# A change to a kernel

A Trainium2 kernel in raw Bass. Each change is traced through the code before it is run; then its result is given, and at the end why.

## The inputs

From the reference program:

~~~python
D_MODEL = 1024
BATCH = 1
SEQ = 512
DEPTH = 1
DEC_BATCH = 8
DEC_SEQ = 8
PAST_LEN = 4096
PAGE_SIZE = 128
D_MIX = D_MODEL
DN_HEADS = 4
DN_DK = 128
DN_DV = 128
DN_QK = DN_HEADS * DN_DK
DN_V = DN_HEADS * DN_DV
DN_CONV = 4
DN_CHUNK = 64
QKV_DIM = 2 * DN_QK + DN_V
SG_GROUPS = 4
SG_CH = (D_MIX - DN_V) // SG_GROUPS
SG_WIDTH = SG_GROUPS * SG_CH
SG_CHUNK = 128
P_IN = QKV_DIM + DN_V + 2 * DN_HEADS + 2 * SG_WIDTH
MEM_LEN = 256
MEM_HEADS = 4
MEM_HD = D_MODEL // MEM_HEADS
PEER_HEADS = 8
PEER_NKEYS = 128
PEER_NEXP = PEER_NKEYS * PEER_NKEYS
PEER_DKEY = 128
PEER_TOPK = 16
PEER_BLOCK = 128
EPS = 1e-6
kernel_name = 'hymba_deltanet_sgu_peer_step'
F32 = jnp.float32
~~~

The reference program's inputs, by name, type and shape:

~~~text
x_prompt: float32 [1, 512, 1024]
x_sample: float32 [8, 8, 1024]
state_delta: float32 [1, 8, 4, 128, 128]
state_conv: float32 [1, 8, 3, 1536]
cache_mem_k: float32 [1, 8, 256, 4, 256]
cache_mem_v: float32 [1, 8, 256, 4, 256]
mem_prompt: float32 [1, 256, 1024]
w_in: float32 [1, 1024, 3080]
conv_w: float32 [1, 4, 1536]
a_log: float32 [1, 4]
dt_bias: float32 [1, 4]
o_norm_g: float32 [1, 128]
sg_ln_g: float32 [1, 4, 128]
sg_ln_b: float32 [1, 4, 128]
sg_w: float32 [1, 4, 128, 128]
sg_b: float32 [1, 4, 128]
w_out: float32 [1, 1024, 1024]
norm_mix_g: float32 [1, 1024]
norm_mem_g: float32 [1, 1024]
mem_norm_g: float32 [1, 1024]
w_mq: float32 [1, 1024, 1024]
w_mk: float32 [1, 1024, 1024]
w_mv: float32 [1, 1024, 1024]
w_mo: float32 [1, 1024, 1024]
norm_ffn_g: float32 [1, 1024]
peer_wq: float32 [1, 1024, 1024]
peer_keys: float32 [1, 8, 2, 128, 64]
peer_u: float32 [1, 16384, 1024]
peer_v: float32 [1, 16384, 1024]
final_norm_g: float32 [1024]
~~~

## The kernel

This version passes the check below. Parts that the changes do not touch are left out, as marked.

~~~python
from contextlib import ExitStack
import numpy as np
import concourse.bass as bass
from concourse import mybir
F32 = mybir.dt.float32
F32R = mybir.dt.float32r
BF16 = mybir.dt.bfloat16
U32 = mybir.dt.uint32
ALU = mybir.AluOpType
ACT = mybir.ActivationFunctionType
AX = mybir.AxisListType.X
P = 128
D = 1024
KT = D // P
# ... lines 15 to 25 left out
NKEY = 128
PH = 8
TOPK = 16
# ... lines 29 to 42 left out
def constant_table():
    t = np.zeros((P, C_N), np.float32)
    s = np.arange(P)[:, None]
    c = np.arange(P)[None, :]
# ... lines 47 to 58 left out
    t[:, C_ROWB:C_ROWB + NB] = s // DS == np.arange(NB)[None, :]
    t[:, C_COLB:C_COLB + NB * NS] = (np.arange(NS)[None, :] // DS == np.arange(NB)[:, None]).reshape(1, -1)
# ... lines 61 to 72 left out
        self.eng, self.sem, self.n = eng, sem, 0
# ... lines 74 to 87 left out
def norm_root(act, cst, ps, n, rstd, sums, roots, bank=0):
    act.wait_ge(sums, 1)
    act.activation(rstd[:, 0:n].rearrange("p (a n) -> p a n", a=2), ps[:, bank:bank + 2, 0:n // 2], ACT.Sqrt,
                   bias=cst[:, C_EPS:C_EPS + 1], scale=1.0 / D).then_inc(roots, 1)
# ... lines 92 to 108 left out
class SplitTiles:
    def __init__(self, nc, ctx, sem, name, first=None):
        sb = lambda n, s, dt=F32: ctx.enter_context(nc.sbuf_tensor(name + n, s, dt))
# ... lines 112 to 115 left out
        else:
            self.hi, self.lo = ([nc.alloc_sbuf_tensor_at(name + n, [P, KT, P], F32R, offset=first + i * 4 * D)[:, :, :]]
                                for i, n in enumerate(("w_hi0", "w_lo0")))
        self.loaded = [sem(f"{name}w_loaded{i}") for i in range(3)]
        self.high, self.low, self.used = sem(name + "w_high"), sem(name + "w_low"), sem(name + "w_used")
# ... lines 121 to 123 left out
    def load(self, sp, m, src):
        if m >= 3:
            sp.wait_ge(self.low, m - 2)
        sp.dma_start(self.raw[:, m % 3], src).then_inc(self.loaded[m % 3], 16)
    def split_high(self, act, m):
        act.wait_ge(self.loaded[m % 3], 16 * (m // 3 + 1))
        if m >= 2:
            act.wait_ge(self.used, m - 1)
        act.copy(self.hi[m % 2], self.raw[:, m % 3]).then_inc(self.high, 1)
    def split_low(self, pool, m):
        pool.wait_ge(self.high, m + 1)
        if m >= 2:
            pool.wait_ge(self.used, m - 1)
        pool.tensor_tensor(self.lo[m % 2], self.raw[:, m % 3], self.hi[m % 2].bitcast(F32), ALU.subtract
                           ).then_inc(self.low, 1)
    def products(self, pe, m, ps, slot, xhi, xlo, chunks=WHOLE, parts=None):
        pe.wait_ge(self.low, m + 1)
# ... lines 141 to 148 left out
def split_input_high(act, x, xhi, ready, high):
    for k in range(KT):
        act.wait_ge(ready, k + 1)
        act.copy(xhi[:, k, :], x[:, k, 0:xhi.shape[2]]).then_inc(high, 1)
def split_input_low(dve, x, xhi, xlo, high, low, k):
    dve.wait_ge(high, k + 1)
    dve.tensor_tensor(xlo[:, k, :], x[:, k, 0:xhi.shape[2]], xhi[:, k, :].bitcast(F32), ALU.subtract
                      ).then_inc(low, 1)
def mixer_inputs(nc, io, sem, hT, cst, gains, rows, ps, cT, zT, vv, gate):
    with ExitStack() as ctx:
        def sb(name, shape, dt=F32):
            return ctx.enter_context(nc.sbuf_tensor("in_" + name, shape, dt))
# ... lines 161 to 173 left out
        h_loaded, loaded = [sem(f"in_h_loaded{i}") for i in range(2)], sem("in_loaded")
        cst_loaded, gains_loaded = sem("in_cst_loaded"), sem("in_gains_loaded")
        squares, sums, roots, normed = sem("in_squares"), sem("in_sums"), sem("in_roots"), sem("in_normed")
        high, low = sem("in_high"), sem("in_low")
# ... lines 178 to 199 left out
        def _(sp):
# ... lines 201 to 208 left out
            sp.dma_start(wab[:, :, :], w_in[:, :, 2048:2056]).then_inc(loaded, 16)
            sp.dma_start(cw[:, :, :], io["conv_w"]).then_inc(loaded, 16)
            sp.dma_start(stc[:, :, :, :], io["state_conv"]).then_inc(loaded, 16)
            sp.dma_start(rows[:, :], io["rows"].partition_broadcast(P)).then_inc(loaded, 16)
# ... lines 213 to 225 left out
        def _(pe):
            pe.wait_ge(cst_loaded, 16)
            norm_sums(pe, cst, nT, ps, NT, squares, sums)
            for i, (kind, x) in enumerate(ITEMS):
# ... lines 230 to 232 left out
                if kind == "ab":
                    pe.wait_ge(loaded, 64)
# ... lines 235 to 239 left out
                elif kind == "tile":
                    tiles.products(pe, x, ps, slot, nhi, nlo, parts=low if x == 0 else None)
# ... lines 242 to 254 left out
        def _(act):
# ... lines 256 to 264 left out
            split_input_high(act, nT, nhi, normed, high)
            act.wait_ge(zeroed, 1)
            act.wait_ge(loaded, 64)
# ... lines 268 to 273 left out
            for i, (kind, x) in enumerate(ITEMS):
# ... lines 275 to 282 left out
                if kind == "ab":
                    act.copy(gate[:, 0:4, :], ps[:, s, 0:32].rearrange("p (i c) -> p i c", c=8))
                    act.copy(gate[0:NS, 4, :], ps[0:NS, s, 32:40]).then_inc(taken, 1)
# ... lines 286 to 290 left out
                elif kind == "turn":
                    for a, (t0, n) in enumerate(TILES[2 * x:2 * x + 2]):
                        ins = act.copy(vv[0:n, 2 * x + a, :], ps[0:n, s + a, :])
                    ins.then_inc(taken, 1)
                elif x < QKV_TILES:
                    act.wait_ge(edges, x + 1)
                    act.copy(pre[:, x % 2, 3:3 + HALF], ps[:, s, 0:HALF])
                    act.copy(pre[:, x % 2, 3 + HALF:3 + SEQ], ps[:, s + 1, 0:SEQ - HALF])
                    act.copy(pre[:, x % 2, 3 + SEQ:].rearrange("p (b t) -> p b t", t=3 + DS)[:, :, 3:],
# ... lines 300 to 320 left out
        def _(dve):
# ... lines 322 to 328 left out
            norm_scale(dve, chain, gains, G_MIX, hT, NT, rstd[:, 0], nT, roots, normed,
                       lambda k: split_input_low(dve, nT, nhi, nlo, high, low, k))
            dve.wait_ge(loaded, 64)
# ... lines 332 to 361 left out
            for m in range(8):
# ... lines 363 to 370 left out
                elif m == 4:
                    chain.after(dve.tensor_tensor(v3, v3, last(st[:, 0, :].unsqueeze(2), P), ALU.subtract))
# ... lines 373 to 391 left out
def mixer_core(nc, io, sem, cst, gains, rows, ps, cT, zT, vv, gate, tiles, stored):
    NTILE = len(TILES)
    with ExitStack() as ctx:
        def sb(name, shape, dt=F32):
            return ctx.enter_context(nc.sbuf_tensor("dl_" + name, shape, dt))
# ... lines 397 to 422 left out
        S = sb("S", [P, 2, H, P])
        loaded, wS_zero, wS_loaded, states = (sem("dl_loaded"), sem("dl_wS_zero"), sem("dl_wS_loaded"),
# ... lines 425 to 456 left out
        def _(sp):
            sp.dma_start(wT[:, :, :], io["sg_wT"].rearrange("g s t -> s g t")).then_inc(loaded, 16)
# ... lines 459 to 698 left out
        def _(act):
            def exps_1(i):
# ... lines 701 to 704 left out
                act.copy(cols[0:n, i, :], ps[0:n, 2, 0:8])
# ... lines 706 to 719 left out
            for j, (l, i) in enumerate(STEPS):
# ... lines 721 to 726 left out
                act.copy(X[0:n, j % 2, :, 0:n], ps[0:n, j % 2, 0:H * n].rearrange("p (h n) -> p h n", h=H)
                         ).then_inc(x_out, 1)
            def take_values(i):
# ... lines 730 to 732 left out
                act.copy(vn[:, i % 2, :, :], ps[:, 1, 0:512].rearrange("p (h v) -> p h v", h=H)).then_inc(vn_ready, 1)
            def take_output(i):
                act.wait_ge(o_mm, i + 1)
                act.copy(cT[:, 8:12, i * P:i * P + P], ps[:, 2, 0:H * P].rearrange("p (h n) -> p h n", h=H)
# ... lines 737 to 761 left out
            act.copy(vns, ps[0:NS, 4, 0:512].rearrange("p (h v) -> p h v", h=H)).then_inc(vns_ready, 1)
# ... lines 763 to 769 left out
            act.copy(cT[:, 8:12, SEQ:NT], ps[:, 5, 0:H * NS].rearrange("p (h n) -> p h n", h=H)).then_inc(os_out, 1)
# ... lines 771 to 778 left out
        def _(dve):
            chain = Chain(dve, dve_seq)
            hn = lambda bank, n, p=P: ps[0:p, bank, 0:H * n].rearrange("p (h n) -> p h n", h=H)
            def decays(i):
                n = TILES[i][1]
                dve.wait_ge(act_a, i + 1)
                for h in range(H):
                    dve.tensor_scalar(dec[i % 2][0:n, h, 0:n], ps[0:n, 7 * (i % 2), h * n:h * n + n],
                                      cols[0:n, i, h:h + 1], 0.0, ALU.subtract, ALU.min)
                dve.tensor_tensor(ecols[0:n, i, 1, :], cols[0:n, i, 4:8], cols[0:n, i, 0:4], ALU.subtract
# ... lines 789 to 821 left out
            dve.wait_ge(loaded, 16)
# ... lines 823 to 826 left out
            for j, (l, i) in enumerate(STEPS):
                n = TILES[i][1]
                if l == 0:
                    dve.wait_ge(x_mm, j + 1)
                    one = over(ident[0:n, 0:n], 1, H)
                    dve.tensor_tensor(Dm[i][0:n, :, 0:n], one, hn(j % 2, n, n), ALU.subtract)
                    dve.tensor_tensor(Em[0:n, i, :, 0:n], one, Mb[0:n, j % 3, :, 0:n], ALU.subtract
# ... lines 834 to 837 left out
                if not final(j):
                    dve.tensor_tensor(Dm[i][0:n, :, 0:n], Dm[i][0:n, :, 0:n], hn(2 + j % 2, n, n), ALU.subtract)
                dve.tensor_tensor(Em[0:n, i, :, 0:n], Em[0:n, i, :, 0:n], hn(4 + j % 2, n, n),
                                  ALU.subtract).then_inc(de_done, 1)
# ... lines 842 to 856 left out
            def remainder(i):
# ... lines 858 to 863 left out
                dve.tensor_tensor(R[:, :, :], bv[:, i], t3, ALU.subtract).then_inc(r_ready, 1)
# ... lines 865 to 880 left out
            def sample_remainder():
# ... lines 882 to 885 left out
                dve.tensor_tensor(Rs, bv[0:NS, 4], t3, ALU.subtract).then_inc(rs_ready, 1)
# ... lines 887 to 929 left out
def mixer_output(nc, io, sem, hT, ps, cT, tiles, stored):
    with ExitStack() as ctx:
# ... lines 932 to 934 left out
        high, low, added = sem("ou_high"), sem("ou_low"), sem("ou_added")
# ... lines 936 to 947 left out
        def _(act):
            for k in range(KT):
                act.copy(ohi[:, k, :], cT[:, 8 + k, :]).then_inc(high, 1)
# ... lines 951 to 955 left out
        def _(pe):
            for m in range(KT):
                if m >= 4:
                    pe.wait_ge(added, m - 3)
                tiles.products(pe, m, ps, m % 4, ohi, olo, parts=None if m else low)
        @block.vector
        def _(dve):
            for k in range(KT):
                dve.wait_ge(high, k + 1)
                dve.tensor_tensor(olo[:, k, :], cT[:, 8 + k, :], ohi[:, k, :].bitcast(F32), ALU.subtract
                                  ).then_inc(low, 1)
# ... lines 967 to 969 left out
def memory_attention(nc, io, sem, hT, cst, gains, ps):
# ... lines 971 to 976 left out
    with ExitStack() as ctx:
        def sb(name, shape, dt=F32):
            return ctx.enter_context(nc.sbuf_tensor("at_" + name, shape, dt))
# ... lines 980 to 984 left out
        mv = sb("mv", [P, 2, D])
# ... lines 986 to 1002 left out
        high, low = sem("at_high"), sem("at_low")
# ... lines 1004 to 1052 left out
        def _(pe):
# ... lines 1054 to 1069 left out
            for m in range(MEMORY, QUERY):
# ... lines 1071 to 1076 left out
                tiles.products(pe, m, ps, m % 4, nhi, nlo, parts=low if m == MEMORY else None)
# ... lines 1078 to 1110 left out
            def mix(i):
# ... lines 1112 to 1122 left out
                for b in range(NB):
# ... lines 1124 to 1127 left out
                    for h in range(4):
                        for m in range(2):
                            mm = pe.matmul(ps[0:NS, 4 + h // 2, (h % 2) * 256:(h % 2 + 1) * 256],
                                           qm[:, b % 2, 2 * h + m], vc[:, m * D + h * 256:m * D + (h + 1) * 256],
# ... lines 1132 to 1161 left out
        def _(act):
# ... lines 1163 to 1169 left out
            for m in range(QUERY):
                tiles.split_high(act, m + 2)
                act.wait_ge(tiles.used, m + 1)
                if m < MEMORY:
                    dst = mkT if m < KT else mvT
                    act.copy(dst[:, m % KT], ps[:, m % 4, 0:MEM]).then_inc(taken, 1)
                else:
                    act.copy(in2(qT[:, m - MEMORY]), pair(ps, m, NT)).then_inc(taken, 1)
                if m < KT:
                    act.activation(qT[:, m, :], hT[:, m, :], ACT.Square).then_inc(squares, 1)
                elif m < MEMORY:
                    if m == KT:
                        norm_root(act, cst, ps, NT, rstd, sums, roots, 4)
                    elif KT + 2 <= m < KT + 6:
                        for k in range(2 * (m - KT - 2), 2 * (m - KT - 1)):
                            act.wait_ge(normed, k + 1)
                            act.copy(nhi[:, k, :], qT[:, k, :]).then_inc(high, 1)
            def turn_out(i):
# ... lines 1188 to 1191 left out
                act.copy(probT[:, i % 2, :, 0:n].rearrange("p (a j) n -> p a j n", a=2),
                         ps[:, 2:4, :].rearrange("p a (j n) -> p a j n", j=4)[:, :, :, 0:n]).then_inc(turned_out, 1)
            def mix_high(i):
                t0, n = TILES[i]
                bank = 4 if i < LAST else 6
                if i == LAST:
                    act.wait_ge(cache_used, 2 * NB)
                    act.copy(mixed_s.rearrange("p (a n) -> p a n", a=2), ps[0:NS, 4:6, :]).then_inc(sample_out, 1)
                act.wait_ge(mixed, i + 1)
                act.copy(nhi[:, :, t0:t0 + n].rearrange("p (a j) n -> p a j n", a=2),
# ... lines 1202 to 1225 left out
        def _(dve):
# ... lines 1227 to 1236 left out
            for k in range(KT):
                split_input_low(dve, qT, nhi, nlo, high, low, k)
# ... lines 1239 to 1242 left out
            def mix_low(i):
# ... lines 1244 to 1247 left out
                dve.tensor_tensor(view(nlo), ps[:, bank:bank + 2, :].rearrange("p a (j n) -> p a j n", j=4)[:, :, :, 0:n],
                                  view(nhi).bitcast(F32), ALU.subtract).then_inc(mixed_low, 1)
# ... lines 1250 to 1283 left out
ND = 384
DT = ND // P
G0 = ND
NG = 2 * P
X0 = NT - NG
PICKS = PH * TOPK
SPICKS = PICKS // 2
NPICK = PICKS + SPICKS
LOWEST = -3.0e38
class Gather:
    FIXED = 5
    SLOTS = 7
    def __init__(self, nc, ctx, sem, hT):
        sb = lambda n, s, dt=F32: ctx.enter_context(nc.sbuf_tensor("ga_" + n, s, dt))
        self.ring = sb("ring", [P, self.FIXED, 2 * D])
        h_flat = hT[:, :, :].rearrange("p k n -> p (k n)")
        self.slots = [self.ring[:, i] for i in range(self.FIXED)] + \
                     [h_flat[:, i * 2 * D:(i + 1) * 2 * D] for i in range(self.SLOTS - self.FIXED)]
        self.flat = self.ring[:, :, :].rearrange("p a b -> p (a b)")
        self.x = sb("x", [P, 2, D])
        self.idx = sb("idx", [P, NPICK], U32)
# ... lines 1305 to 1311 left out
    def u(self, n):
        return self.slots[n % self.SLOTS][:, 0:D]
    def v(self, n):
        return self.slots[n % self.SLOTS][:, D:2 * D]
# ... lines 1316 to 1331 left out
    def add(self, dve, n, acc):
# ... lines 1333 to 1335 left out
        if n == PICKS:
# ... lines 1337 to 1344 left out
class Found:
    def __init__(self, nc, ctx, sem):
        place = ctx.enter_context(nc.sbuf_tensor("found", [P, 2, 16 * DT + 24, TOPK], F32))
        self.place = place[:, :, :, :].rearrange("p q r a -> p (q r a)")
        self.best = place[:, 0]
        self.where = place[:, 1].bitcast(U32)
# ... lines 1351 to 1381 left out
def peer_scores(nc, io, sem, hT, cst, gains, ps, xhi, xlo, scores, gather, found, early):
    with ExitStack() as ctx:
        def sb(name, shape, dt=F32):
            return ctx.enter_context(nc.sbuf_tensor("ps_" + name, shape, dt))
# ... lines 1386 to 1389 left out
        qS = gather.x[:, 1, :].rearrange("p (h t) -> p h t", h=PH)
        rstd = gather.x[:, 0, 0:NT]
        tiles = SplitTiles(nc, ctx, sem, "ps_")
        kbd = sb("kbd", [P, PH, 2 * NKEY])
        roots, normed = sem("ps_roots"), sem("ps_normed")
        taken, low, g_high, g_low = sem("ps_taken"), sem("ps_low"), sem("ps_g_high"), sem("ps_g_low")
        keys_zero, keys_loaded = sem("ps_keys_zero"), sem("ps_keys_loaded")
        score_mm, score_out, high, dve_seq = (sem("ps_score_mm"), sem("ps_score_out"), sem("ps_high"),
                                              sem("ps_dve_seq"))
        doubled, q_zero = sem("ps_doubled"), sem("ps_q_zero")
        turned, turned_out, acc_ready, saved = (sem("ps_turned"), sem("ps_turned_out"), sem("ps_acc_ready"),
                                                sem("ps_saved"))
        ident = cst[:, C_ID:C_ID + P]
        block = ctx.enter_context(nc.Block())
        @block.sync
        def _(sp):
            w = io["peer_wq"].rearrange("(k p) c -> p k c", p=P)
            for m in range(KT):
                tiles.load(sp, m, w[:, :, m * P:(m + 1) * P])
                if m == 3:
                    sp.wait_ge(keys_zero, 1)
                    sp.dma_start(kbd[0:64, :, 0:NKEY], io["keysT"][0:64]).then_inc(keys_loaded, 16)
# ... lines 1412 to 1419 stand in the diff
            pool.memset(kbd[:, :, :], 0.0).then_inc(keys_zero, 1)
            pool.memset(qS[:, :, :], 0.0).then_inc(q_zero, 1)
            for m in range(KT):
                tiles.split_low(pool, m)
            pool.wait_ge(early.high, 1)
            pool.tensor_tensor(early.ulo[:, 0], early.u[:, 0], early.uhi[:, 0].bitcast(F32), ALU.subtract
                               ).then_inc(early.low, 1)
        @block.tensor
        def _(pe):
            def products(m):
                if m >= 2:
                    pe.wait_ge(taken, m - 1)
                pe.wait_ge(tiles.low, m + 1)
                for k in range(KT):
                    if m == 0:
                        pe.wait_ge(low, k + 1)
# ... lines 1436 to 1459 left out
            head_scores(PH - 1)
            pe.wait_ge(score_out, PH)
# ... lines 1462 to 1472 left out
        def _(act):
            act.activation(rstd.rearrange("p (a n) -> p a n", a=2), ps[:, 6:8, 0:HALF], ACT.Sqrt,
                           bias=cst[:, C_EPS:C_EPS + 1], scale=1.0 / D).then_inc(roots, 1)
            tiles.split_high(act, 0)
            tiles.split_high(act, 1)
            for k in range(KT):
                act.wait_ge(normed, k + 1)
                act.copy(xhi[:, k, :], nT[:, k, 0:ND]).then_inc(high, 1)
                act.copy(ghi[:, k, :], nT[:, k, X0:NT]).then_inc(g_high, 1)
            def take_scores(h):
                act.wait_ge(score_mm, h + 1)
                ins = act.copy(scores[:, 0:16 * (DT + 1), :].rearrange("p (t r) k -> p t r k", r=16)[:, :, 2 * h:2 * h + 2, :],
                               ps[:, 6:8, :].rearrange("p a (t r k) -> p (a t) r k", t=2, r=2))
                if h >= 4:
                    r = 16 * (DT + 1) + 2 * (h - 4)
                    ins = act.copy(scores[:, r:r + 2, :].rearrange("p r k -> p (r k)"), ps[:, 5, 0:256])
                ins.then_inc(score_out, 1)
            act.wait_ge(q_zero, 1)
            for m in range(KT):
# ... lines 1492 to 1494 left out
                act.copy(qT[:, m, 0:X0], ps[:, 2 * (m % 2), 0:X0])
                s = NS * (m // 4)
                act.copy(qS[:, m, s:s + NS], ps[:, 2 * (m % 2) + 1, NG - NS:NG])
                act.copy(qT[:, m, X0:NT], ps[:, 2 * (m % 2) + 1, 0:NG]).then_inc(taken, 1)
                if m:
                    take_scores(m - 1)
            take_scores(PH - 1)
            act.wait_ge(early.loaded[0], 16)
            act.copy(early.uhi[:, 0], early.u[:, 0]).then_inc(early.high, 1)
            for i in range(2):
                act.wait_ge(turned, i + 1)
                act.copy(gather.x[:, i, :], bank_pair(ps, 4 + 2 * i)).then_inc(turned_out, 1)
        @block.vector
        def _(dve):
            chain = Chain(dve, dve_seq)
            def lows(k):
                dve.wait_ge(high, k + 1)
                dve.tensor_tensor(xlo[:, k, :], nT[:, k, 0:ND], xhi[:, k, :].bitcast(F32), ALU.subtract
                                  ).then_inc(low, 1)
                dve.wait_ge(g_high, k + 1)
                dve.tensor_tensor(glo[:, k, :], nT[:, k, X0:NT], ghi[:, k, :].bitcast(F32), ALU.subtract
# ... lines 1516 to 1526 left out
QUADS = ND // 4
EARLY = 36
LATE = 34
LOOP_PICKS = EARLY + QUADS // PER_STEP + LATE
SLOTS = 72
FIRST_PICK = 13
VECTOR_LOW = FIRST_SPREAD + QUADS // PER_STEP + 2
def pick_step(n):
    if n < EARLY - 2:
        return FIRST_PICK + 11 * n // 9
    if n < EARLY:
        return FIRST_SPREAD - 1
    if n < LOOP_PICKS - LATE:
        return FIRST_SPREAD + n - EARLY
    return FIRST_SPREAD + QUADS // PER_STEP + 9 * (n - LOOP_PICKS + LATE) // 8
class FirstU:
# ... lines 1543 to 1552 stand in the diff
        flat = scores[:, :, :].rearrange("p c k -> p (c k)")
        self.w = flat[:, 0:8 * ND].rearrange("p (s b t) -> p s b t", s=2, b=4)
        self.g = flat[:, 8 * ND:16 * ND].rearrange("p (s k b t) -> p s k b t", s=2, k=ND // 32, b=4)
        self.v = flat[:, 16 * ND:16 * ND + 2 * D].rearrange("p (e d) -> p e d", e=2)
        self.w_loaded = [sem(f"po_w_loaded{i}") for i in range(2)]
        self.g_loaded = [sem(f"po_g_loaded{i}") for i in range(2)]
        self.v_loaded = [sem(f"po_v_loaded{i}") for i in range(2)]
        self.h_stored = [sem(f"ex_h_stored{i}") for i in range(2)]
        self.weighted = sem("po_weighted")
    def load_w(self, sp, io, i):
        for c in range(2):
            sp.wait_ge(self.h_stored[c], 16 * i)
        sp.dma_start(self.w[:, i % 2], io["acts"][i - 1]).then_inc(self.w_loaded[i % 2], 16)
    def load_g(self, sp, io, i):
        q = (i - 1) % (NKEY // 4)
        sp.dma_start(self.g[:, i % 2], io["gates"].rearrange("k p e t -> p k e t")[:, :, 4 * q:4 * q + 4, :]
                     ).then_inc(self.g_loaded[i % 2], 16)
    def weigh(self, dve, s, b0, b1):
        x = self.w[:, s, b0:b1].rearrange("p b (k t) -> p b k t", t=32)
        return dve.tensor_tensor(x, x, self.g[:, s, :, b0:b1].rearrange("p k b t -> p b k t"), ALU.mult)
def peer_experts(nc, io, sem, cst, ps, xhi, xlo, scores, gather, found, output, early):
    NG_QUADS = 8
# ... lines 1575 to 1586 stand in the diff
        digits = cst[:, C_IOTA:C_IOTA + TOPK + 1]
        picks = sb("picks", [P, DT, 3, PICKS])
# ... lines 1589 to 1595 stand in the diff
        l_flat = s_flat[:, 16 * DT * P:16 * (DT + 1) * P]
        cand = l_flat[:, 0:PH * SLOTS].rearrange("p (h c) -> p h c", h=PH)
        quads = [found.place[:, 0:1024], found.place[:, 1024:2048], s_flat[:, 64 * P:72 * P]]
        hot = [x.rearrange("p (i t k) -> p i t k", i=2, t=4) for x in quads]
        u_loaded, high, low = early.loaded, early.high, early.low
        products, gelus = sem("ex_products"), sem("ex_gelus")
        h_stored = output.h_stored
        seq, chosen, dropped, exps, gated = (sem("ex_seq"), sem("ex_chosen"), sem("ex_dropped"), sem("ex_exps"),
                                             sem("ex_gated"))
        turned, turned_out = sem("ex_turned"), sem("ex_turned_out")
        hots, scaled, spread_mm, spread_out = (sem("ex_hots"), sem("ex_scaled"), sem("ex_spread_mm"),
                                               sem("ex_spread_out"))
        spread_stored = [sem(f"ex_spread_stored{i}") for i in range(2)]
        ident = cst[:, C_ID:C_ID + P]
# ... lines 1610 to 1620 stand in the diff
            sp.dma_start(output.v[:, :, :], io["peer_v"].rearrange("(p e) d -> p e d", p=P)[:, NKEY - 4:NKEY - 2, :]
                         ).then_inc(output.v_loaded[0], 16)
            output.load_w(sp, io, 1)
            output.load_g(sp, io, 1)
        @block.gpsimd
        def _(pool):
            def rest(j):
# ... lines 1628 to 1634 stand in the diff
                before = n - gather.SLOTS
                step = 8 if before < 0 else pick_step(min(before + 2, LOOP_PICKS - 1)) + 1
                at.setdefault(min(step, NKEY), []).append(n)
            rest(1)
            for j in range(NKEY + 1):
                x = j - FIRST_SPREAD
                if 0 < x < QUADS // PER_STEP:
                    pool.wait_ge(hots, PER_STEP * (x + 1))
                if 0 < x <= QUADS // PER_STEP:
                    rest(j + 1)
                if j + 2 < VECTOR_LOW and not 0 <= x < QUADS // PER_STEP:
                    rest(j + 2)
                for n in at.get(j, []):
                    if n == 0:
                        pool.wait_ge(chosen, 1)
                    elif n == PICKS:
                        pool.wait_ge(chosen, 2)
                    gather.fetch(pool, io, n)
# ... lines 1653 to 1662 stand in the diff
                    ins = act.activation(hot[q % 3][:, 1, t], hot[q % 3][:, 1, t], ACT.Copy,
                                         scale=pickT[:, 2, 4 * q + t:4 * q + t + 1])
                ins.then_inc(scaled, 1)
            def evict(q):
                g = q // NG_QUADS
                act.wait_ge(spread_mm, q + 1)
                if q % NG_QUADS == 0 and g >= 2:
                    act.wait_ge(spread_stored[g % 2], 16 * (g // 2))
                c = 4 * (q % NG_QUADS)
                act.copy(spread[g % 2][:, :, c:c + 4], ps[:, 2 + q % 2, :].rearrange("p (t e) -> p e t", t=4)
                         ).then_inc(spread_out, 1)
            at = {}
            for n in range(LOOP_PICKS):
                at.setdefault(pick_step(n), []).append(n)
            first(1)
            for j in range(NKEY + 1):
                if j >= 1:
                    act.wait_ge(products, j)
                    c = (j - 1) // 2 % 2
                    if j - 1 == NKEY - 4:
                        for i in range(2):
                            act.wait_ge(spread_stored[i], 16 * (ND // 64))
                    elif (j - 1) % 2 == 0 and 4 <= j - 1 < NKEY - 4:
                        act.wait_ge(h_stored[c], 16 * ((j - 1) // 4))
                    dst = h[:, c, (j - 1) % 2] if j - 1 < NKEY - 4 else output.w[:, 0, j - 1 - NKEY + 4]
                    act.activation(dst, ps[:, (j - 1) % 2, 0:ND], ACT.Gelu_apprx_tanh).then_inc(gelus, 1)
                if j + 2 < NKEY:
                    first(j + 2)
                if j % 2 == 0 and 0 < j <= NKEY - 4:
                    act.wait_ge(gelus, j)
                    c = (j // 2 - 1) % 2
                    act.dma_start(io["acts"][(j - 2) // 4, :, 2 * c:2 * c + 2, :], h[:, c]).then_inc(h_stored[c], 16)
# ... lines 1695 to 1697 left out
                if j == FIRST_SPREAD - 2:
                    act.wait_ge(dropped, 2)
                    act.activation(drops[:, :], drops[:, :], ACT.Exp).then_inc(exps, 1)
                if j == FIRST_SPREAD:
                    scale(0)
                    scale(1)
                for x in range(PER_STEP):
                    q = PER_STEP * (j - FIRST_SPREAD) + x
                    if 0 < q <= QUADS:
                        evict(q - 1)
                    if 0 <= q < QUADS - 2:
                        scale(q + 2)
                    if q > 0 and q % NG_QUADS == 0 and q <= QUADS:
                        g = q // NG_QUADS - 1
                        act.wait_ge(spread_out, q)
# ... lines 1713 to 1718 stand in the diff
                pe.wait_ge(scaled, q + 1)
                if q >= 2:
                    pe.wait_ge(spread_out, q - 1)
                for t in range(4):
                    mm = pe.matmul(ps[:, 2 + q % 2, t * P:(t + 1) * P], hot[q % 3][:, 0, t], hot[q % 3][:, 1, t],
                                   start=True, stop=True)
                mm.then_inc(spread_mm, 1)
            for j in range(NKEY):
                if j == FIRST_SPREAD:
                    pe.wait_ge(gated, 2)
                    for t in range(DT):
                        if t >= 2:
                            pe.wait_ge(turned_out, t - 1)
                        for q in range(3):
                            mm = pe.transpose(ps[:, 2 + t % 2, q * P:(q + 1) * P], picks[:, t, q, :], ident)
                        mm.then_inc(turned, 1)
                    pe.wait_ge(turned_out, DT)
                pe.wait_ge(low, j + 1)
                if j >= 2:
                    pe.wait_ge(gelus, j - 1)
                for k in range(KT):
                    for n, (w, x) in enumerate(((uhi, xhi), (uhi, xlo), (ulo, xhi))):
                        mm = pe.matmul(ps[:, j % 2, 0:ND], w[:, j % 3, k, :], x[:, k, :],
# ... lines 1742 to 1748 left out
        def _(dve):
# ... lines 1750 to 1765 left out
            def select(row, nh, drop, out, between):
                nj = nh * TOPK
# ... lines 1768 to 1776 left out
                for c in range(nh):
                    ins = dve.max(top[:, c, 0:8], cand[:, c, :])
                after(ins, True)
                for c in range(nh):
                    ins = dve.max_index(topi[:, c, 0:8], top[:, c, 0:8], cand[:, c, :])
                after(ins, True)
                for c in range(nh):
                    ins = dve.match_replace(cand[:, c, :], top[:, c, 0:8], cand[:, c, :], LOWEST)
                after(ins, True)
                between(4)
                for c in range(nh):
                    ins = dve.max(top[:, c, 8:16], cand[:, c, :])
                after(ins, True)
                for c in range(nh):
                    ins = dve.max_index(topi[:, c, 8:16], top[:, c, 8:16], cand[:, c, :])
                after(ins, True)
                between(5)
                dve.tensor_tensor(drop, top[:, 0:nh, :], last(top[:, 0:nh, 0:1], TOPK), ALU.subtract)
                flat = topi[:, 0:nh, :].rearrange("p h a -> p (h a)")
                c3, p2 = code[:, :, 0:nj], power[:, :, 0:nj]
                dve.tensor_scalar(c3[:, 0], flat, TOPK - 1, TOPK, ALU.bitwise_and, ALU.bitwise_or)
# ... lines 1798 to 1803 left out
                after(dve.tensor_scalar(c3[:, 1], c3[:, 2], TOPK - 1, None, ALU.bitwise_and))
# ... lines 1805 to 1807 left out
                eq = l_flat[:, 0:nj * TOPK].rearrange("p (j a) -> p j a", a=TOPK)
                e4 = eq.rearrange("p (h j) a -> p h j a", h=nh)
                for q in range(2):
                    after(dve.tensor_tensor(eq, last(p2[:, q].bitcast(F32).unsqueeze(2), TOPK),
                                            over(digits[:, 1 - q:1 - q + TOPK], 1, nj), ALU.is_equal))
                    after(dve.tensor_tensor(e4, e4, over(wheref[:, 0:nh, q, :], 2, TOPK), ALU.mult))
# ... lines 1814 to 1817 left out
            heads = lambda ap: ap.rearrange("p (h a) -> p h a", a=TOPK)
            def list_rows(c0, n):
                dve.scalar_tensor_tensor(out=gather.idx[:, c0:c0 + n], in0=gpick[0][:, 0:n], scalar=float(NKEY),
                                         in1=gpick[1][:, 0:n], op0=ALU.mult, op1=ALU.add).then_inc(chosen, 1)
            SAMPLE = 16 * (DT + 1)
            found.stage(dve, scores, [16 * DT + 2 * h for h in range(FOUND_HEADS, PH)] +
                        [SAMPLE + 2 * (h - 4) for h in range(FOUND_HEADS, PH)])
            select(16 * DT, PH, heads(gather.gate[:, 0:PICKS]), gpick, nothing)
            list_rows(0, PICKS)
            dve.wait_ge(chosen, 1)
            select(SAMPLE, PH // 2, heads(gather.gate[:, PICKS:NPICK]), gpick, nothing)
            list_rows(PICKS, SPICKS)
            dve.tensor_copy(idle[:, 0:1], idle[:, 1:2]).then_inc(dropped, 1)
            def norm_gates(d, nh, out, k):
# ... lines 1832 to 1834 left out
                dve.tensor_tensor(out, d, last(total[:, 1, 0:nh].unsqueeze(2), TOPK), ALU.mult).then_inc(gated, 1)
            at = [0]
            def two_picks(i):
                for n in range(at[0], min(at[0] + 2, EARLY - 2)):
                    pick(n)
                at[0] = min(at[0] + 2, EARLY - 2)
            found.stage(dve, scores, [16 * t + 2 * h for t in range(2) for h in range(FOUND_HEADS, PH)])
            g = heads(gather.gate[:, :])
            norm_gates(g, NPICK // TOPK, g, 1)
            two_picks(0)
            for t in range(DT):
                if t == 2:
                    found.stage(dve, scores, [16 * t + 2 * h for h in range(PH)], two_picks)
                select(16 * t, PH, heads(drops[:, t * PICKS:(t + 1) * PICKS]), [picks[:, t, q, :] for q in range(2)], two_picks)
            for n in range(at[0], EARLY - 2):
# ... lines 1850 to 1855 left out
            dve.tensor_tensor(picks[:, :, 2, :].rearrange("p i (h a) -> p i h a", a=TOPK),
                              d3.rearrange("p (i h) a -> p i h a", h=PH),
                              last(total[:, 1, :].rearrange("p (i h) -> p i h", h=PH).unsqueeze(3), TOPK),
# ... lines 1859 to 1861 left out
            for t in range(DT):
                dve.wait_ge(turned, t + 1)
                dve.tensor_copy(pickT[:, :, t * P:(t + 1) * P],
                                ps[:, 2 + t % 2, 0:3 * P].rearrange("p (q t) -> p q t", q=3)).then_inc(turned_out, 1)
            dve.wait_ge(turned_out, DT)
            for q in range(QUADS):
                if q >= 3:
                    dve.wait_ge(spread_mm, q - 2)
                dve.tensor_tensor(hot[q % 3][:, 0], over(iota, 1, 4), last(pickT[:, 0, 4 * q:4 * q + 4].unsqueeze(2), P),
                                  ALU.is_equal)
                dve.tensor_tensor(hot[q % 3][:, 1], over(iota, 1, 4), last(pickT[:, 1, 4 * q:4 * q + 4].unsqueeze(2), P),
                                  ALU.is_equal).then_inc(hots, 1)
                if q % PER_STEP == PER_STEP - 1:
                    pick(EARLY + q // PER_STEP)
            dve.wait_ge(low, VECTOR_LOW)
            lows = VECTOR_LOW
# ... lines 1878 to 1884 stand in the diff
                    rest(lows)
                    lows += 1
                pick(n)
            for j in range(lows, NKEY):
                rest(j)
            for n in range(LOOP_PICKS - 2, LOOP_PICKS):
                gather.add(dve, n, acc)
            dve.wait_ge(output.g_loaded[0], 16)
            dve.wait_ge(gelus, NKEY - 1)
            output.weigh(dve, 0, 0, 3).then_inc(output.weighted, 1)
def peer_output(nc, io, sem, cst, ps, scores, gather, found, first):
    GROUPS = NKEY // 4
    HC = ND + NS
    with ExitStack() as ctx:
        def sb(name, shape, dt=F32):
            return ctx.enter_context(nc.sbuf_tensor("po_" + name, shape, dt))
        v_late = sb("v", [P, 2, D])
        v_pairs = [first.v, v_late]
        v = lambda e: v_pairs[e // 2 % 2][:, e % 2]
        vhi = sb("vhi", [P, 4, D], F32R)
        vlo = sb("vlo", [P, 4, D], F32R)
        w = first.w
        whi = sb("whi", [P, 2, 4, ND], F32R)
        hC = sb("hC", [P, KT, HC])
        wlo = sb("wlo", [P, 2, 4, ND], F32R)
        acc_s, gain = found.place[:, 0:D], found.place[:, D:2 * D]
        y3 = sb("y3", [P, D])
# ... lines 1912 to 1923 left out
        pick_of = [None] * NKEY
# ... lines 1925 to 1927 left out
        DONE3 = next(e for e in range(NKEY) if pick_of[e] == PICKS + 2) + 2
# ... lines 1929 to 1933 left out
        def _(sp):
            def load_v(m):
                if m >= 4:
                    sp.wait_ge(v_low, m - 2)
                c = (m - 4) % NKEY
# ... lines 1939 to 1945 left out
            for e in range(NKEY):
                if e == 5:
                    for c in range(2):
                        sp.wait_ge(first.h_stored[c], 16 * (NKEY // 4 - 1))
                if e in (5, 7, 9, 11):
                    k = e - 5
                    sp.dma_start(hC[:, k:k + 2, 0:ND], io["saved"][:, k:k + 2, 0:ND]).then_inc(h_loaded, 16)
                    sp.dma_start(hC[:, k:k + 2, ND:HC], io["saved"][:, k:k + 2, SEQ:NT]).then_inc(h_loaded, 16)
                if e == 19:
                    sp.dma_start(gain[:, :], io["final_g"].partition_broadcast(P)).then_inc(gain_loaded, 16)
                if e % 2 == 0 and e + 4 < NKEY:
# ... lines 1957 to 1969 left out
        def root(act, i):
            n = size_of(i)
            if i == 0:
                act.wait_ge(gather.summed, PICKS)
# ... lines 1974 to 1978 left out
            act.activation(stat[0:n, 1, i:i + 1], stat[0:n, 0, i:i + 1], ACT.Sqrt, bias=cst[0:n, C_EPS:C_EPS + 1],
                           scale=1.0 / D).then_inc(roots, 1)
        @block.scalar
        def _(act):
            def high(e):
# ... lines 1984 to 1986 left out
                act.copy(vhi[:, e % 4], v(e)).then_inc(v_high, 1)
            def first_w(q):
# ... lines 1989 to 1991 left out
                act.copy(whi[:, q % 2], w[:, q % 2]).then_inc(w_high, 1)
            high(0)
            for b in range(4):
                act.wait_ge(weighted, 1 if b < 3 else 2)
                act.copy(whi[:, 0, b], w[:, 0, b]).then_inc(w_high, 1)
            high(1)
            high(2)
            for e in range(NKEY):
                if e + 3 < NKEY:
                    high(e + 3)
# ... lines 2002 to 2010 left out
        def _(pe):
            for e in range(NKEY):
# ... lines 2013 to 2015 left out
                for t in range(DT):
                    for n, (x, y) in enumerate(((whi, vhi), (whi, vlo), (wlo, vhi))):
                        for a in range(2):
                            mm = pe.matmul(ps[:, 2 * t + a, :], x[:, s, e % 4, t * P:(t + 1) * P],
                                           y[:, e % 4, a * 512:(a + 1) * 512], start=(e == 0 and n == 0),
                                           stop=(e == NKEY - 1 and n == 2), skip_group_check=True)
                    if e == NKEY - 1:
                        mm.then_inc(whole, 1)
                if e < NKEY - 1:
# ... lines 2025 to 2033 left out
            for a in range(2):
                pe.matmul(ps[0:NS, 6 + a, :], cst[:, C_FOLD:C_FOLD + NS], acc_s[:, a * 512:(a + 1) * 512],
                          start=True, stop=False, skip_group_check=True)
                for k in range(4):
                    mm = pe.matmul(ps[0:NS, 6 + a, k * P:(k + 1) * P], hC[:, 4 * a + k, ND:HC], ident,
# ... lines 2039 to 2041 left out
        def _(dve):
# ... lines 2043 to 2047 left out
            def rest_w(q):
                dve.wait_ge(w_high, q + 4)
                dve.tensor_tensor(wlo[:, q % 2], w[:, q % 2], whi[:, q % 2].bitcast(F32), ALU.subtract
                                  ).then_inc(w_low, 1)
            def rest(e):
                dve.wait_ge(v_high, e + 1)
                dve.tensor_tensor(vlo[:, e % 4], v(e), vhi[:, e % 4].bitcast(F32), ALU.subtract
                                  ).then_inc(v_low, 1)
            def target(n):
                return bank_pair(ps, 6) if n < PICKS else acc_s[:, :]
# ... lines 2058 to 2066 left out
            for b in range(4):
                dve.wait_ge(w_high, b + 1)
                dve.tensor_tensor(wlo[:, 0, b], w[:, 0, b], whi[:, 0, b].bitcast(F32), ALU.subtract).then_inc(w_low, 1)
                if b in (1, 2):
                    rest(b)
            for e in range(NKEY):
                if e % 4 == 0 and e // 4 + 1 < GROUPS:
                    weigh(e // 4 + 1)
                if e + 3 < NKEY:
# ... lines 2076 to 2079 left out
                if n is not None:
                    gather.product(dve, n, gather.x[:, 0 if n < PICKS else 1, :])
# ... lines 2082 to 2090 left out
def build(nc, io):
    with ExitStack() as ctx:
        def sb(name, shape, dt=F32):
            return ctx.enter_context(nc.sbuf_tensor(name, shape, dt))
        held = []
        def sem(name):
            held.append(nc.alloc_semaphore(name=name))
            return held[-1]
# ... lines 2099 to 2121 left out
        with ExitStack() as peer:
            gather = Gather(nc, peer, sem, hT)
            found = Found(nc, peer, sem)
            scores = peer.enter_context(nc.sbuf_tensor("scores", [P, 16 * DT + 24, NKEY], F32))
            with ExitStack() as dense:
                xhi = dense.enter_context(nc.sbuf_tensor("xhi", [P, KT, ND], F32R))
                xlo = dense.enter_context(nc.sbuf_tensor("xlo", [P, KT, ND], F32R))
                first = Firsts(sem, scores)
                early = FirstU(nc, sem)
                peer_scores(nc, io, sem, hT, cst, gains, ps, xhi, xlo, scores, gather, found, early)
                peer_experts(nc, io, sem, cst, ps, xhi, xlo, scores, gather, found, first, early)
            peer_output(nc, io, sem, cst, ps, scores, gather, found, first)
def feature_major(a):
    a = np.asarray(a)
    return np.ascontiguousarray(a.T.reshape(-1, P, a.shape[0]).transpose(1, 0, 2))
def token_major(a):
    return np.ascontiguousarray(a.transpose(2, 1, 0).reshape(a.shape[2], -1))
def layouts(x):
    g = lambda a: np.asarray(a).reshape(-1, P).T
    return {
        "xT": feature_major(np.concatenate([np.asarray(x["x_prompt"]).reshape(SEQ, D),
                                            np.asarray(x["x_sample"]).reshape(NS, D)])),
        "consts": constant_table(),
        "gains": np.ascontiguousarray(np.concatenate(
            [g(x[k]) for k in ("norm_mix_g", "norm_mem_g", "mem_norm_g", "norm_ffn_g", "final_norm_g", "o_norm_g")], 1)),
        "rows": np.concatenate([np.asarray(x[k]).reshape(-1) for k in
                                ("a_log", "dt_bias", "sg_ln_g", "sg_ln_b", "sg_b")]),
        "w_in": np.asarray(x["w_in"])[0],
        "w_out": np.asarray(x["w_out"])[0],
        "conv_w": np.ascontiguousarray(np.asarray(x["conv_w"])[0].T.reshape(QKV_TILES, P, CONV).transpose(1, 0, 2)),
        "state_conv": np.ascontiguousarray(np.asarray(x["state_conv"])[0].transpose(2, 0, 1)
                                           .reshape(QKV_TILES, P, NB, 3).transpose(1, 0, 2, 3)),
        "sg_wT": np.ascontiguousarray(np.asarray(x["sg_w"])[0].transpose(0, 2, 1)),
        "state_delta": np.asarray(x["state_delta"])[0],
        "memT": feature_major(np.asarray(x["mem_prompt"])[0]),
        **{k: np.asarray(x[k])[0] for k in ("w_mq", "w_mk", "w_mv", "w_mo")},
        "cacheT": np.ascontiguousarray(np.asarray(x["cache_mem_k"])[0].reshape(NB, MEM, KT, P).transpose(0, 3, 2, 1)),
# ... lines 2159 to 2165 stand in the diff
    }
OUTPUTS = {
    "y": (NT, D), "delta_prompt": (P, H, P), "conv_prompt": (P, QKV_TILES, 3), "mem_k": (P, KT, MEM),
    "mem_v": (P, 2, D), "delta_sample": (P, H, NB, P), "conv_sample": (P, QKV_TILES, NB, 3), "vrows": (NS, 512),
}
def make(nc, x):
    arrays = layouts(x)
    io = {n: nc.dram_tensor("in_" + n, list(a.shape), F32, kind="ExternalInput").ap() for n, a in arrays.items()}
    io |= {n: nc.dram_tensor("out_" + n, list(s), F32, kind="ExternalOutput").ap() for n, s in OUTPUTS.items()}
    io["acts"] = nc.dram_tensor("acts", [NKEY // 4, P, 4, ND], F32, kind="Internal").ap()
    io["gates"] = nc.dram_tensor("gates", [ND // 32, P, P, 32], F32, kind="Internal").ap()
    io["saved"] = nc.dram_tensor("saved", [P, KT, NT], F32, kind="Internal").ap()
    build(nc, io)
    return {"in_" + n: a for n, a in arrays.items()}
def kernel(**inputs):
# ... lines 2181 to 2185 left out
    o = {n: np.asarray(r["out_" + n]) for n in OUTPUTS}
    y = o["y"]
    rows_of = lambda a: a.transpose(2, 1, 0).reshape(a.shape[2], -1)
    return (
        y[:SEQ].reshape(1, SEQ, D),
        y[SEQ:].reshape(NB, DS, D),
        np.ascontiguousarray(o["delta_prompt"].transpose(1, 0, 2))[None, None],
        np.ascontiguousarray(rows_of(o["conv_prompt"])).reshape(1, 1, 3, -1),
        np.ascontiguousarray(token_major(o["mem_k"])).reshape(1, 1, MEM, 4, 256),
        np.ascontiguousarray(o["mem_v"].transpose(1, 0, 2)).reshape(1, 1, MEM, 4, 256),
        np.ascontiguousarray(o["delta_sample"].transpose(2, 1, 0, 3))[None],
        np.ascontiguousarray(o["conv_sample"].transpose(2, 3, 1, 0)).reshape(1, NB, 3, -1),
        o["vrows"].reshape(1, NB, DS, 512),
    )
~~~

## The check

Each version is built for the chip and then run in the instruction-level simulator with its race detector on. The run must end, and the outputs must be finite and agree with the reference within bounds. A version can fail by a data race, a semaphore race, a deadlock, NaN or inf, wrong values, a read of memory that it has not written, or a refusal by the build. The simulator fills memory that was never written with NaN and refuses most reads of bytes that still belong to an earlier tile.

## Change 1, to the kernel above

~~~diff
--- before.py
+++ after.py
@@ -1412,8 +1412,7 @@
                     sp.dma_start(kbd[64:P, :, NKEY:2 * NKEY], io["keysT"][64:P]).then_inc(keys_loaded, 16)
             sp.dma_start(io["saved"], hT[:, :, :]).then_inc(saved, 16)
             sp.wait_ge(tiles.used, KT)
-            for j in range(2):
-                sp.dma_start(early.u[:, j], io["uT"][j]).then_inc(early.loaded[j], 16)
+            sp.dma_start(early.u[:, 0:2], io["uT"][0]).then_inc(early.loaded[0], 16)
             sp.wait_ge(saved, 16)
         @block.gpsimd
         def _(pool):
@@ -1543,10 +1542,10 @@
     def __init__(self, nc, sem):
         place = -(-nc.sbuf_base // 32) * 32
         at = lambda n, s, dt, o: nc.alloc_sbuf_tensor_at("ex_first_" + n, s, dt, offset=place + o)
-        self.u = at("u", [P, 3, KT, P], F32, 0)
-        self.uhi = at("uhi", [P, 3, KT, P], F32R, 12 * D)
-        self.ulo = at("ulo", [P, 3, KT, P], F32R, 24 * D)
-        self.loaded = [sem(f"ex_u_loaded{i}") for i in range(3)]
+        self.uhi = at("uhi", [P, 3, KT, P], F32R, 0)
+        self.ulo = at("ulo", [P, 3, KT, P], F32R, 12 * D)
+        self.u = at("u", [P, 4, KT, P], F32, 24 * D)
+        self.loaded = [sem(f"ex_u_loaded{i}") for i in range(2)]
         self.high, self.low = sem("ex_high"), sem("ex_low")
 class Firsts:
     def __init__(self, sem, scores):
@@ -1575,12 +1574,14 @@
     with ExitStack() as ctx:
         def sb(name, shape, dt=F32):
             return ctx.enter_context(nc.sbuf_tensor("ex_" + name, shape, dt))
-        sb("u_place", [P, 9, KT, P])
+        sb("u_place", [P, 10, KT, P])
         u, uhi, ulo = early.u, early.uhi, early.ulo
         h = sb("h", [P, 2, 2, ND])
-        top = sb("top", [P, PH, TOPK])
-        topi = sb("topi", [P, PH, TOPK], U32)
-        code = sb("code", [P, 3, PICKS], U32)
+        pickT = sb("pickT", [P, 3, ND])
+        lists = pickT[:, :, :].rearrange("p q t -> p (q t)")
+        top = lists[:, 0:PICKS].rearrange("p (h a) -> p h a", a=TOPK)
+        topi = lists[:, PICKS:2 * PICKS].bitcast(U32).rearrange("p (h a) -> p h a", a=TOPK)
+        code = lists[:, 2 * PICKS:5 * PICKS].bitcast(U32).rearrange("p (q j) -> p q j", q=3)
         power = ps[:, 3, 2 * PICKS:4 * PICKS].bitcast(U32).rearrange("p (q j) -> p q j", q=2)
         second = ps[:, 3, 0:PICKS].rearrange("p (h a) -> p h a", a=TOPK)
         wheref = ps[:, 3, 0:PH * 2 * TOPK].rearrange("p (h q a) -> p h q a", q=2, a=TOPK)
@@ -1589,7 +1590,6 @@
         drops = sb("drops", [P, DT * PICKS])
         gpick = [ps[:, 2, 0:PICKS], sb("gpick", [P, PICKS])[:, :]]
         total = sb("total", [P, 2, DT * PH])
-        pickT = sb("pickT", [P, 3, ND])
         idle = sb("idle", [P, 2])
         s_flat = scores[:, :, :].rearrange("p c k -> p (c k)")
         spread = [s_flat[:, i * 32 * P:(i + 1) * 32 * P].rearrange("p (e t) -> p e t", t=32) for i in range(2)]
@@ -1610,11 +1610,11 @@
         block = ctx.enter_context(nc.Block())
         @block.sync
         def _(sp):
-            for j in range(NKEY):
-                if j + 2 < NKEY:
-                    if j >= 1:
-                        sp.wait_ge(low, j)
-                    sp.dma_start(u[:, (j + 2) % 3], io["uT"][j + 2]).then_inc(u_loaded[(j + 2) % 3], 16)
+            for m in range(1, NKEY // 2):
+                if m >= 2:
+                    sp.wait_ge(low, 2 * m - 2)
+                c = 2 * (m % 2)
+                sp.dma_start(u[:, c:c + 2], io["uT"][m]).then_inc(u_loaded[m % 2], 16)
             for c in range(2):
                 sp.wait_ge(spread_stored[c], 16 * (ND // 64))
             output.load_g(sp, io, 0)
@@ -1628,7 +1628,7 @@
                 pool.wait_ge(high, j + 1)
                 if j >= 3:
                     pool.wait_ge(products, j - 2)
-                pool.tensor_tensor(ulo[:, j % 3], u[:, j % 3], uhi[:, j % 3].bitcast(F32), ALU.subtract
+                pool.tensor_tensor(ulo[:, j % 3], u[:, j % 4], uhi[:, j % 3].bitcast(F32), ALU.subtract
                                    ).then_inc(low, 1)
             at = {}
             for n in range(LOOP_PICKS + 4):
@@ -1653,10 +1653,10 @@
         @block.scalar
         def _(act):
             def first(j):
-                act.wait_ge(u_loaded[j % 3], 16 * (j // 3 + 1))
+                act.wait_ge(u_loaded[j // 2 % 2], 16 * (j // 4 + 1))
                 if j >= 3:
                     act.wait_ge(products, j - 2)
-                act.copy(uhi[:, j % 3], u[:, j % 3]).then_inc(high, 1)
+                act.copy(uhi[:, j % 3], u[:, j % 4]).then_inc(high, 1)
             def scale(q):
                 act.wait_ge(hots, q + 1)
                 for t in range(4):
@@ -1713,6 +1713,8 @@
                         act.dma_start(io["gates"][g], spread[g % 2]).then_inc(spread_stored[g % 2], 16)
                 for n in at.get(j, []):
                     gather.weigh(act, n)
+            for c in range(2):
+                act.wait_ge(h_stored[c], 16 * (NKEY // 4 - 1))
         @block.tensor
         def _(pe):
             def quad(q):
@@ -1878,7 +1880,7 @@
             def rest(j):
                 dve.wait_ge(high, j + 1)
                 dve.wait_ge(products, j - 2)
-                dve.tensor_tensor(ulo[:, j % 3], u[:, j % 3], uhi[:, j % 3].bitcast(F32), ALU.subtract
+                dve.tensor_tensor(ulo[:, j % 3], u[:, j % 4], uhi[:, j % 3].bitcast(F32), ALU.subtract
                                   ).then_inc(low, 1)
             for n in range(LOOP_PICKS - LATE, LOOP_PICKS):
                 while lows < min(pick_step(n) + 2, NKEY):
@@ -2159,7 +2161,7 @@
         "cache_v": np.ascontiguousarray(np.asarray(x["cache_mem_v"])[0].reshape(NB, 2, P, D).transpose(0, 2, 1, 3)),
         "peer_wq": np.asarray(x["peer_wq"])[0],
         "keysT": np.ascontiguousarray(np.asarray(x["peer_keys"])[0].transpose(1, 3, 0, 2).reshape(P, PH, NKEY)),
-        "uT": np.ascontiguousarray(np.asarray(x["peer_u"])[0].reshape(NKEY, NKEY, KT, P).transpose(1, 3, 2, 0)),
+        "uT": np.ascontiguousarray(np.asarray(x["peer_u"])[0].reshape(NKEY, NKEY // 2, 2, KT, P).transpose(1, 4, 2, 3, 0)),
         "peer_v": np.asarray(x["peer_v"])[0],
         "uv": np.concatenate([np.asarray(x["peer_u"])[0], np.asarray(x["peer_v"])[0]], 1),
         "final_g": np.asarray(x["final_norm_g"]),
~~~

### Trace

1. The diff, in order.
 - `peer_scores` sync block: two DMAs of one tile each become one DMA `early.u[:, 0:2] <- io["uT"][0]`, incrementing `early.loaded[0]` by 16.
 - `FirstU`: `uhi` at 0, `ulo` at 12*D, `u` (now 4 slots) at 24*D; `loaded` shrinks from 3 semaphores to 2.
 - `peer_experts` allocations: `u_place` 9 to 10 tiles; `pickT` moves up and its bytes also hold `top`, `topi`, `code`.
 - Sync loop: pairs m = 1..63 into slots 2*(m%2).
 - Pool `rest`, ACT `first`, DVE `rest`: `u` index j%4, `uhi`/`ulo` still j%3.
 - ACT tail: two waits on `h_stored`.
 - `layouts`: `uT` becomes pair-major.

2. Layout of `uT`. Before, `.reshape(NKEY, NKEY, KT, P).transpose(1,3,2,0)` gave [b, p, k, a]. Now `.reshape(NKEY, NKEY // 2, 2, KT, P).transpose(1, 4, 2, 3, 0)` gives [m, p, i, k, a], with b = 2m+i. `io["uT"][m]` is [128, 2, 8, 128], the shape of `u[:, c:c+2]`. Tile j lands in slot 2*(m%2)+i = j%4: j=5 is m=2, i=1, slot 1; j=127 is m=63, slot 3. Each partition moves 8 KiB in contiguous order. Values are the same.

3. Load counts against ACT waits. `act.wait_ge(u_loaded[j // 2 % 2], 16 * (j // 4 + 1))`.
 - j=0: peer_scores waits `early.loaded[0]` at 16, met by the single DMA. j=1: index 0, 16, the same DMA.
 - j=2,3: index 1, 16: m=1.
 - j=4: index 0, 32: m=2. j=66: index 1, 16*17=272: odd m up to 33 are 17 loads.
 - j=124: index 0, 512: even m 0..62 are 32 loads. j=127: index 1, 512: odd m 1..63 are 32.
 Can two DMAs in flight on one semaphore fill each other's count, as the Trainium skill's DMA page warns? m=2 is issued after `low >= 2`, and those lows follow highs that waited `loaded[0] >= 16`. m=3 needs `low >= 4`, hence high 2 and 3, hence `loaded[1] >= 16`. Only one DMA per semaphore is in flight.

4. Overwriting `u`. m reloads the slots of tiles 2m-4 and 2m-3; `sp.wait_ge(low, 2 * m - 2)` requires lows 0..2m-3. At m=2 this is tiles 0 and 1; at m=63, `low >= 124` covers 122 and 123. ACT's read of a tile comes before its low through `high`. Low increments move from Pool to DVE at `VECTOR_LOW`, behind `dve.wait_ge(low, VECTOR_LOW)`. No early overwrite. m=1 touches slots 2,3 only, which have no earlier reader in this block.

5. Does pairing make a cycle? ACT at step j calls `first(j + 2)`. For even j it needs load m=(j+2)/2, which needs `low >= j`; the old load of tile j+2 also needed `low >= j`. For odd j it needs only `low >= j-1`, weaker. Low j-1 needs high j (from ACT step j-3) and products up to j-3, all earlier. At j=125, `first(127)` needs m=63 and `low >= 124`. No new edge closes a loop.

6. Slots mod 3 for `uhi`/`ulo`: their write waits `products >= j-2`, so tile j-3 has been consumed. Mixing j%4 and j%3 is consistent in all three producers, and PE reads `w[:, j % 3, k, :]`.

7. `early` overlays `peer_scores` buffers. Per partition: `uhi` 0-12 KiB, `ulo` 12-24, `u` 24-40. Writes inside `peer_scores` are u[0:2] at 24-32 KiB after `tiles.used >= KT`, uhi[0] at 0-4, ulo[0] at 12-16. The last two ranges were already written at or before those moments in the old version (u by DMA at 0-8, uhi[0] at 12-16). New is 24-32 KiB released at `tiles.used`; formerly only 24-28 was written, and only after `early.high`.
 Could `kbd`, read by later head scores, lie there? The allocations before `tiles` (for ghi, glo, nT, qT) are among lines left out. If ghi and glo are local, 8 KiB each, raw tiles start no lower than 16 and w_hi no lower than 28, both finished at `used >= 8`, with `kbd` no lower than 44. If neither were local, kbd would begin lower, and a race would follow if it began below 32. The printed lines do not decide this; it remains the main open risk. A 40 KiB ring can hold nT and qT at 18 KiB each but not also ghi and glo unless nT and qT share bytes, which favours the harmless layout without proving it.

8. Space in `peer_experts`, from the `dense` base: xhi+xlo 24576, u_place 40960, h 6144, pickT 4608, picks 4608, drops 1536, gpick 512, total 192, idle 8: 83144 bytes. `peer_output`, starting where xhi did, already allocates at least v 8192 + vhi 16384 + vlo 16384 + whi 12288 + hC 14336 + wlo 12288 + y3 4096 = 83968. The new total is below an allocation that builds. `u_place` is 10*4096 = 40 KiB, matching 24+16 KiB.

9. The alias of lists on `pickT`. top 0-128, topi 128-256, code 256-640 of 1152 words; disjoint. Views keep [P,8,16], [P,8,16] U32 and [P,3,128] U32, SBUF, 4-byte, unit step, so the max, max_index and bitwise operands stay legal. Who writes `pickT` first? `dve.tensor_copy(pickT[...])` after `turned`, which follows PE's `gated >= 2`. The final normalisation of gates comes after the last `select` on the same DVE, so lists are dead by then. ACT reads pickT only after `hots`; the gather reads `gather.idx` and gpick is separate. No clash.

10. `h` now sits at 64-70 KiB from the dense base (24 + 40). In `peer_output`, hC spans 52-66 and wlo 66-78. hC loads wait for `h_stored`, but DVE's first wlo writes do not print such a wait. Do the last h stores still read h then? The added tail waits `16 * (NKEY // 4 - 1)` = 496 per c. Stores happen at even j = 2..124: 62, split 31 per c, 31*16 = 496. The wait is reachable and covers every store before the block ends; this closes the new overlap. `load_w` waiting on the same semaphores has smaller thresholds and is unaffected.

11. Leftovers: the name `loaded[2]` has no remaining user in the printed lines. The old `early.loaded[1]` DMA, not awaited inside `peer_scores`, is gone; the merged one is awaited by ACT inside `peer_scores`.

12. Weighing. Indices, counts, reuse, list lifetimes and space close. The riskiest new access with a complete proof is wlo over h, closed by `act.wait_ge(h_stored[c], 16 * (NKEY // 4 - 1))`. The 24-32 KiB early load rests on `sp.wait_ge(tiles.used, KT)` and a partly unseen layout; a race there is the only live alternative. The forecast is a pass.

Verdict before the run: it passes the check (chance of passing: 86 in 100).

### Result

The version passed the check. It also gave the right result on a Trainium2 chip.

## Why change 1 passed

A near version failed with a data race:

~~~text
RaceCondition: Single-core race (core 0)
WRITE(po_wlo) without proper synchronization with prior op READ(ex_h) that updates ex_h_stored0 to 496, but this WRITE only waited on ex_h_stored0 >= 480 since its last clear or decrement (44 increments before that are not counted). The prior op is SDMA packets on HWDGE queue of Activation (qActDynamicHW) engines 0,1,2,3,4,5,6,7,8,9,10,11,12,13,14,15 (#72 on engine 0).
[cut]
~~~

From that version to this one:

~~~diff
--- before.py
+++ after.py
@@ -1714,4 +1714,6 @@
                 for n in at.get(j, []):
                     gather.weigh(act, n)
+            for c in range(2):
+                act.wait_ge(h_stored[c], 16 * (NKEY // 4 - 1))
         @block.tensor
         def _(pe):
~~~

`sb("u_place", [P, 10, KT, P])` is 4 KiB larger, so from the `xhi` base `h` moves from 60-66 KiB to 64-70 KiB. In `peer_output`, `hC` covers 52-66 KiB and `wlo` 66-78 KiB. Before the change `h` lay wholly under `hC`, whose loads come after `sp.wait_ge(first.h_stored[c], 16 * (NKEY // 4 - 1))`, so that wait protected it. Now 4 KiB of `h` lie under `wlo`, which the Vector engine writes early with no such wait in its printed lines.

The ACT queue's last `acts` stores may still be reading `h` then. The added tail `act.wait_ge(h_stored[c], 16 * (NKEY // 4 - 1))` waits for 496, the full 31 stores of each half, inside the block that owns `h`. The Trainium skill's DMA page states the rule: only the full completion count says that a DMA's data has landed.

The near version lacks only those two lines. Its message names WRITE(po_wlo) against READ(ex_h), with 496 needed and only 480 waited. The 480 is likely ACT's own reuse wait, `16 * ((j - 1) // 4)` at j - 1 = 120.

The trace in hindsight. The forecast was right. Step 10 decided it: it placed `h` at 64-70 KiB and `wlo` at 66-78 KiB, counted 31 stores per half and closed the overlap with the tail wait of 496; the near run's message confirms this.

One clause of step 10 is false: "`load_w` waiting on the same semaphores has smaller thresholds". `load_w` waits for `16 * i`, and `weigh(e // 4 + 1)` reaches group 31, whose load waits for 496, equal to the tail; this does no harm.

Step 7 rested on left-out allocations and a guess about where `ghi` and `glo` lie. The pass settles for the simulator that the early load at 24-32 KiB meets no live `kbd`; the chip gave the right result in its run.

To carry over. When a scratch buffer grows and shifts its neighbours, recompute which later buffers now overlay each one that an outgoing DMA still reads. Check that something that shows that DMA complete, such as a wait for its full count, comes before every new overlapping write by a compute engine, not only before the old one.
